# A change to a kernel

A Trainium2 kernel in raw Bass. Each change is traced through the code before it is run; then its result is given, and at the end why.

## The inputs

From the reference program:

~~~python
D_MODEL = 1024
BATCH = 1
SEQ = 256
DEPTH = 2
D_MIX = D_MODEL
MLA_HEADS = 4
MLA_NOPE = 128
MLA_ROPE = 64
MLA_V = 128
Q_LORA = 384
KV_LORA = 256
ROPE_BASE = 10000.0
Q_BLOCK = 128
MLA_W = MLA_HEADS * MLA_V
POOL_WINDOWS = (2, 4, 8, 16)
POOL_GROUPS = 4
POOL_CH = 64
POOL_W = POOL_GROUPS * POOL_CH
M_HEADS = 4
M_HEAD_DIM = 64
M_W = M_HEADS * M_HEAD_DIM
M_CONV = 4
M_CHUNK = 64
D_FF = 2816
FFN_CONV = 3
LN_EPS = 1e-5
RMS_EPS = 1e-6
ALPHA = (2 * DEPTH) ** 0.25
BETA = (8 * DEPTH) ** -0.25
IN_SIZES = (Q_LORA, KV_LORA, MLA_ROPE, POOL_W, M_W, M_W, M_W, M_HEADS, M_HEADS)
D_IN = Q_LORA + KV_LORA + MLA_ROPE + POOL_W + 3 * M_W + 2 * M_HEADS
CHUNK = 64
N_PREV_CHUNKS = 8
BAND = (N_PREV_CHUNKS + 1) * CHUNK
BAND_PAD = N_PREV_CHUNKS * CHUNK
D_CONV = D_MODEL // 2
D_ATT = D_MODEL - D_CONV
D_MIX_2 = D_CONV + D_ATT
HEAD_DIM = 64
N_HEADS = D_ATT // HEAD_DIM
CONV_WIDTH = 31
MAX_REL = 128
N_REL = 2 * MAX_REL + 1
D_IN_COLS = 2 * D_CONV + 3 * D_ATT
N_EXPERTS = 8
def setup_inputs(seed=0):
    out = dict(first_inputs(seed))
    for name, value in second_inputs(seed + 1).items():
        if name != "x":
            out[name + "_2"] = value
    return out
def setup_inputs(seed=0):
    import zlib
    import numpy as np
    out = dict(_drawn_inputs(seed))
    spreads = {}
    factors = {'g_qn': 8.0,
     'g_kvn': 8.0,
     's_pool': 8.0,
     'b_mconv': 8.0,
     'b_i': 8.0,
     'g_mh': 8.0,
     'b_fconv': 4.993,
     'norm_mix_g_2': 8.0,
     'norm_ffn_g_2': 3.49,
     'conv_b_2': 5.883,
     'conv_ln_g_2': 8.0,
     'conv_ln_b_2': 8.0,
     'q_norm_g_2': 8.0,
     'k_norm_g_2': 8.0,
     'moe_b_router_2': 31.698}
    for name, (base, spread) in spreads.items():
        noise = np.random.default_rng([zlib.crc32(name.encode()), seed]).standard_normal(out[name].shape)
        drawn = base * np.exp(spread * noise) if base else spread * noise
        out[name] = __import__('jax').numpy.asarray(drawn.astype(out[name].dtype))
    for name, factor in factors.items():
        out[name] = (out[name] * factor).astype(out[name].dtype)
    return out
~~~

## The kernel

This version passes the check below. Parts that the changes do not touch are left out, as marked.

~~~python
from contextlib import ExitStack
import concourse.bass as bass
import numpy as np
from concourse import mybir
F32 = mybir.dt.float32
F32R = mybir.dt.float32r
I32 = mybir.dt.int32
U32 = mybir.dt.uint32
ALU = mybir.AluOpType
ACT = mybir.ActivationFunctionType
AX_X = mybir.AxisListType.X
S = 256
D = 1024
DEPTH = 2
ALPHA = (2 * DEPTH) ** 0.25
FF = 2816
NJ = FF // 128
# ... lines 18 to 38 left out
for _l in range(DEPTH):
    _fields += [(f"g_qn{_l}", 3), (f"g_kvn{_l}", 2), (f"s_pool{_l}", 2), (f"w_mconv{_l}", 8), (f"b_mconv{_l}", 2),
                (f"b_i{_l}", 1), (f"b_f{_l}", 1), (f"g_mh{_l}", 2), (f"ln1_g{_l}", 8), (f"ln1_b{_l}", 8),
                (f"ln2_g{_l}", 8), (f"ln2_b{_l}", 8), (f"w_fconv{_l}", 3 * NJ), (f"b_fconv{_l}", NJ),
# ... lines 43 to 52 left out
    def up(self, *names):
        self.n += 1
        for name in names:
            self.value[name] = self.n
        return self.sem, 1
# ... lines 58 to 80 left out
    def wait_ge(self, sem, value):
        if value > self.seen.get(sem.name, 0):
            self.seen[sem.name] = value
            self.eng.wait_ge(sem, value)
class Norm:
    def __init__(self, name, src, kt, about, eps, ready, before, direct=2, sq="ACT"):
        self.name, self.src, self.kt, self.about, self.eps = name, src, kt, about, eps
        self.ready, self.before, self.direct, self.sq = ready, before, direct, sq
def build(nc, t, dense=False):
    with ExitStack() as ctx:
        def sb(name, shape, dt=F32):
            return ctx.enter_context(nc.sbuf_tensor(name, shape, dt))
        def sem(name):
            return ctx.enter_context(nc.semaphore(name))
        ring_t = sb("ring", [128, NSLOT, SLOT])
        xT = sb("xT", [128, 8, S])
        hT_at = -(-nc.sbuf_base // 32) * 32
        hT = sb("hT", [128, 8, S])
        XC = sb("XC", [128, 8, S])
        SQ = sb("SQ", [128, 8, S])
        assert nc.sbuf_base == hT_at + 4 * 3 * 2048
        RS = sb("RS", [128, 3, S])
        RSTD = sb("RSTD", [128, 3, S])
        assert nc.sbuf_base == hT_at + 4 * (3 * 2048 + 6 * S)
        cst_at = -(-nc.sbuf_base // 32) * 32
        cst = sb("cst", [128, CST_N])
        vec = sb("vec", [128, VEC_N])
        HH_at = -(-nc.sbuf_base // 32) * 32
        HH = sb("HH", [128, 8, S], F32R)
        HL = sb("HL", [128, 8, S], F32R)
        assert nc.sbuf_base == HH_at + 4 * 2 * 2048
        whi = sb("whi", [128, NHALF, HALF], F32R)
        wlo = sb("wlo", [128, NHALF, HALF], F32R)
        side_at = -(-nc.sbuf_base // 32) * 32
        side = sb("side", [128, 3072])
        assert nc.sbuf_base == side_at + 4 * 3072
        side_2 = sb("side_2", [128, 1024])
        assert nc.sbuf_base == side_at + 4 * 4096
        modT = sb("modT", [128, DEPTH, 48])
        amod = sb("amod", [128, 2, 8])
        cact = sb("cact", [128, 8])
        small = sb("small", [128, 128])
        icnt = sb("icnt", [128, 1], I32)
        idx8 = sb("idx8", [128, 2, 8], U32)
        AREN = 14336
        base = -(-nc.sbuf_base // 32) * 32
        arena = sb("arena", [128, AREN])
# ... lines 128 to 134 stand in the diff
              [nc.alloc_sbuf_tensor_at("xg_hh", [128, 8, 2, 128], F32R, offset=HH_at),
               nc.alloc_sbuf_tensor_at("xg_ht", [128, 8, 2, 128], F32R, offset=hT_at)]]
        PSEL = nc.alloc_sbuf_tensor_at("psel", [128, 2, NE, 128], F32R, offset=hT_at + 4 * 2048)
        YSL = nc.alloc_sbuf_tensor_at("ysl", [128, 1024], F32R, offset=hT_at + 4 * 4096)
        extra_at = [hT_at + 4 * (2 * 2048 + 1024), cst_at + 4 * (-(-CST_HEAD // 8) * 8)]
        assert 4 * (-(-CST_HEAD // 8) * 8 + 2048) <= 4 * CST_N
        EXTRA = [[nc.alloc_sbuf_tensor_at(f"extra_{x}{i}", [128, 1024], F32R, offset=at_ + 4096 * (x == "lo"))
                  for i, at_ in enumerate(extra_at)] for x in ("hi", "lo")]
        HSH = [over(f"hsh{i}", 12288 + 512 * i, 4, 128) for i in range(2)]
        HSL = [over(f"hsl{i}", 13312 + 512 * i, 4, 128) for i in range(2)]
        PS = [ctx.enter_context(nc.psum_tensor(f"bank{i}", [128, 512], F32)) for i in range(8)]
        ring_2 = nc.alloc_sbuf_tensor_at("ring_2", [128, 2, 2048], F32, offset=side_at)
        side_in = [side[:, 1024 * i:1024 * i + 1024] for i in range(2)]
        side_acc = [side[:, 2048:3072], side_2[:, :]]
        s_slot = [sem(f"slot_{i}") for i in range(NSLOT + 2)]
        s_side = [sem(f"ada_in_{i}") for i in range(2)]
        s_cst, s_cst2, s_vec, s_x, s_x2, s_out = (sem(n) for n in ("cst_in", "cst2_in", "vec_in", "x_in", "x2_in", "out_stored"))
        s_bias = [sem(f"bias_in_{i}") for i in range(DEPTH)]
        s_moe = sem("moe_lo")
        p_w, p_norm, p_lstm, p_mla, p_mod, p_att, p_rout = (
            Signal(sem(n)) for n in ("weights_used", "norm_sums", "lstm_products", "mla_products", "mod_sums",
                                     "att_products", "route_products"))
        a_hi, a_norm, a_proj, a_lstm, a_mla, a_mix, a_ffn, a_mod, a_att, a_rout = (
            Signal(sem(n)) for n in ("weights_hi", "norm_act", "proj_out", "lstm_act", "mla_act", "mix_hi", "ffn_act",
                                     "mod_act", "att_act", "route_act"))
        v_lo, v_norm, v_proj, v_lstm, v_mla, v_mix, v_res, v_ffn, v_mod, v_tap, v_att, v_rout, v_win = (
            Signal(sem(n)) for n in ("weights_lo", "norm_dve", "proj_dve", "lstm_dve", "mla_dve", "mix_lo", "residual",
                                     "ffn_dve", "mod_dve", "taps_dve", "att_dve", "route_dve", "windows"))
        g_pad, g_mod = (
            Signal(sem(n)) for n in ("pads", "mod_pool"))
        r_w, r_mm, r_hi, r_act, r_vec = (Signal(sem(n)) for n in ("routed_used", "routed_products", "routed_hi", "routed_act",
                                                                  "routed_dve"))
        d_w, d_mm, d_hi, d_act, d_vec = (Signal(sem(n)) for n in ("dense_used", "dense_products", "dense_hi", "dense_act",
                                                                  "dense_dve"))
        moe_lo = {"r": Signal(s_moe), "d": Signal(s_moe)}
        signals = [p_w, p_norm, p_lstm, p_mla, p_mod, p_att, p_rout, a_hi, a_norm, a_proj, a_lstm, a_mla, a_mix, a_ffn, a_mod,
                   a_att, a_rout, v_lo, v_norm, v_proj, v_lstm, v_mla, v_mix, v_res, v_ffn, v_mod, v_tap, v_att, v_rout, v_win, g_pad,
                   g_mod, r_w, r_mm, r_hi, r_act, r_vec, d_w, d_mm, d_hi, d_act, d_vec,
                   moe_lo["r"], moe_lo["d"]]
        def C(name):
            o, w = CST[name]
            return cst[:, o:o + w]
        def W(name, i=0, n=None):
            o, w = VEC[name]
            return vec[:, o + i:o + i + (n or 1)]
        ident, ones = C("ident"), C("ones")
# ... lines 181 to 205 left out
        for l in range(DEPTH):
# ... lines 207 to 219 left out
            for j in range(NJ):
                chunk(("w_up", l, j), t["w_up"][l, j], (8, 256), "col" if j else None)
            for m in range(8):
                for c in range(2):
                    chunk(("w_down", l, m, c), t["w_down"][l, m, c], (11, 128), "k")
        for l in range(DEPTH):
# ... lines 226 to 229 left out
            if l == 0:
                for j in range(NJ):
                    chunk(("ffn_gu", j), t["ffn_gu"][j], (8, 256), "col" if j else None)
                for m in range(8):
                    for c in range(2):
                        chunk(("ffn_down", m, c), t["ffn_down"][m, c], (11, 128), "k")
# ... lines 236 to 238 left out
        for n in range(len(seq) + 1):
# ... lines 240 to 243 left out
            if n > 0:
                for c in range(2):
                    chunk(("down", *seq[n - 1], c), t["moe_down"][seq[n - 1][0], seq[n - 1][1], c], (2, 1024), "k")
# ... lines 247 to 305 left out
        li, fp, nab, ee, lf, Bc, aa, MM = (xT[0:4, i, :] for i in range(8))
# ... lines 307 to 313 left out
        GC = [arena[:, 2 * NJ * S + S * i:2 * NJ * S + S * i + S] for i in range(3)]
# ... lines 315 to 324 left out
        places += [hT[:, i // 2, 128 * (i % 2):128 * (i % 2) + 128] for i in range(16)]
# ... lines 326 to 332 left out
        HNH, HNL = over("hnh", 0, 2, 1024), flat(HL[:, :, :]).rearrange("p (i c) -> p i c", i=2)
        SELT = over("selt", ar.at, NE, S)
# ... lines 335 to 337 left out
        YSH = over("ysh", ar.at, 1024)
# ... lines 339 to 352 left out
        def after_out(l):
            return lambda k: v_res("out", l, k)
        def after_down(l):
            return lambda k: v_res("down", l, k)
        N = {}
        N["ln0"] = Norm("ln0", xT, 8, True, "eps5", x_in, None)
        N["ln1", 0] = Norm(("ln1", 0), xT, 8, True, "eps5", after_out(0), "ln0")
        N["ln2", 0] = Norm(("ln2", 0), xT, 8, True, "eps5", after_down(0), ("ln1", 0))
        N["ln1", 1] = Norm(("ln1", 1), xT, 8, True, "eps5", after_out(1), ("ln2", 0))
        N["ln2", 1] = Norm(("ln2", 1), xT, 8, True, "eps5", after_down(1), ("ln1", 1))
        N["rms0", 0] = Norm(("rms0", 0), xT, 8, False, "eps6", lambda k: a_norm(("ln2", 1), "dst", k), ("ln2", 1), direct=8,
                            sq="DVE")
        N["cln", 0] = Norm(("cln", 0), CA, 4, True, "eps6", lambda k: conv_made(0, k), ("rms0", 0), direct=4)
        N["rms1", 0] = Norm(("rms1", 0), xT, 8, False, "eps6", lambda k: v_res("out2", 0, k), ("cln", 0))
        N["rms0", 1] = Norm(("rms0", 1), xT, 8, False, "eps6", lambda k: v_res("down2", k), ("rms1", 0))
        N["cln", 1] = Norm(("cln", 1), CA, 4, True, "eps6", lambda k: conv_made(1, k), ("rms0", 1), direct=4)
        N["rms1", 1] = Norm(("rms1", 1), xT, 8, False, "eps6", lambda k: v_res("out2", 1, k), ("cln", 1))
# ... lines 370 to 376 left out
        BANK = {}
        def pe_program(pe):
# ... lines 379 to 389 left out
            def mm(out, lhsT, rhs, start, stop):
                return pe.matmul(out, lhsT, rhs, start=start, stop=stop, skip_group_check=True)
            def mm3(out, a, b, start, stop):
                mm(out, a[0], b[0], start, False)
                mm(out, a[0], b[1], False, False)
                return mm(out, a[1], b[0], False, stop)
# ... lines 396 to 439 left out
            def pair_whole(key, until):
                n = CH[key]
                b = take(*key, until=until)
                w = raw_tile(n)
                pe.wait_ge(*ARRIVED[n])
                for k in range(8):
                    pe.wait_ge(*whole_h(k))
                    for m in range(2):
                        tm = mm(b[:, S * m:S * m + S], w[:, k, 128 * m:128 * m + 128], hT[:, k, :], k + m == 0, k == 7)
                tm.then_inc(*p_w.up(("raw", n), (*key, 0), (*key, 1)))
            def pair(key, src, until):
                n = CH[key]
                b = take(*key, until=until)
                for m in range(2):
                    w = half(n, m)
                    for k in range(8):
                        pe.wait_ge(*ready_h(src, k))
                        tm = mm3(b[:, S * m:S * m + S], [x[:, k, :] for x in w], H(k), k == 0, k == 7)
                    tm.then_inc(*p_w.up(("half", n, m), (*key, m)))
            def pair_by_tiles(key, src, until):
                n = CH[key]
                b = take(*key, until=until)
                held.add(BANK[key])
                for m in range(2):
                    w = half(n, m)
                    for k in range(8):
                        pe.wait_ge(*ready_h(src, k))
                        tm = mm3(b[:, S * m:S * m + S], [x[:, k, :] for x in w], H(k), k == 0, k == 7)
                        if k == 7:
                            tm.then_inc(*p_w.up(("half", n, m), (*key, m)))
                        yield
                held.discard(BANK[key])
            def single(key, made, until, order=(4, 5, 6, 7, 0, 1, 2, 3)):
                n = CH[key]
                for m in range(2):
                    b = take(*key, m, until=until(m))
                    w = half(n, m)
                    for i, k in enumerate(order):
                        pe.wait_ge(*made(k))
                        tm = mm3(b[:, 0:S], [x[:, k, :] for x in w], H(k), i == 0, i == 7)
                    tm.then_inc(*p_w.up(("half", n, m), (*key, m)))
            def downs(key, m, until, beside):
                b = take(*key, m, until=until)
                n = 0
                for c in range(2):
                    at_ = CH[(*key, m, c)]
                    beside()
                    for i in range(2):
# ... lines 488 to 494 stand in the diff
                b = take(*name, until=until)
                pe.wait_ge(*waits)
                mm(b[:, 0:S], ones, diag, True, True).then_inc(*p_mla.up(name))
            def modulation():
                for _ in range(11):
                    yield
                for l in range(DEPTH):
                    for g in range(6):
                        b = take("mod", l, g, until=[(v_mod, "mod", l, g)])
                        pe.wait_ge(*v_mod("acc", 8 * (6 * l + g) + 7))
                        for j in range(8):
                            tm = mm(b[:, j:j + 1], side_acc[g % 2][:, 128 * j:128 * j + 128], ones[:, 0:1], True, True)
                        tm.then_inc(*p_mod.up(("mod", l, g)))
                        for _ in range(8):
                            yield
                while True:
                    yield
            mod = modulation()
            for k in range(8):
                norm_tile(N["ln0"], k)
            busy(4, "start")
            norm_finish(N["ln0"])
            for l in range(DEPTH):
                src = IN[l]
                pair_whole(("w_in", l, 1), [(a_proj, "cqs0", l)])
                pair(("w_in", l, 2), src, [(a_proj, "xp1", l)])
                pair(("w_in", l, 3), src, [(a_proj, "ckvs", l)])
                def sums(name, squares, ks, until):
                    b = take(*name, until=until)
                    pe.wait_ge(*squares)
                    for k in ks:
                        for i in range(2):
                            tm = mm(b[:, i:i + 1], SQ[:, k, 128 * i:128 * i + 128], ones[:, 0:1], i == 0 and k == ks[0],
                                    k == ks[-1])
                    tm.then_inc(*p_mla.up(name))
                sums(("q_sums", l), a_proj("cqs1", l), (0, 1, 2), [(a_mla, "dev_q", l)])
                pair(("w_in", l, 4), src, [(v_proj, "rot", l, "kr")])
                sums(("kv_sums", l), a_proj("ckvs", l), (4, 5), [(a_mla, "dev_kv", l)])
                spread(("q1", l), RS[:, 1, :], [(v_mla, "cq", l)], v_mla("diag", l, 0))
                n = CH["w_v", l]
                bb = [take("v", l, i, until=[(a_lstm, "xv", l, i)]) for i in range(2)]
                for h_ in range(2):
                    w = half(n, h_)
                    for i in range(2):
                        for k in range(4):
                            kk = 4 * h_ + k
                            tm = mm3(bb[i][:, 0:264], H(kk, 128 * i, 128 * i + 128), [x[:, k, :] for x in w], kk == 0, kk == 7)
# ... lines 542 to 545 left out
                for h_ in range(2):
                    w = half(n, h_)
                    for k in range(4):
                        kk = 4 * h_ + k
                        tm = mm3(b[:, 0:S], [x[:, k, :] for x in w], H(kk), kk == 0, kk == 7)
# ... lines 551 to 618 left out
                for h in range(4):
                    b = take("selh", l, h, until=[(v_lstm, "ex1", l, h)])
                    pe.wait_ge(*v_lstm("M", l))
                    mm(b[:, 0:S], C("selh")[:, 128 * h:128 * h + 128], xT[:, 7, :], True, True).then_inc(*p_lstm.up(("selh", l, h)))
# ... lines 623 to 656 left out
                def out_first(ks):
                    for m in range(2):
                        if m not in bo:
                            bo[m] = take("w_out", l, 0, m, until=[(v_res, "out", l, m)])
                        w = half(n0, m)
                        for k in ks:
                            pe.wait_ge(*v_mix("mix", l, k))
                            tm = mm3(bo[m][:, 0:S], [x[:, k, :] for x in w], H(k), k == 4, k == 7)
# ... lines 665 to 682 left out
                for c in range(4):
                    if c > 0:
                        single(("w_out", l, c), lambda k: v_mix("mix", l, k), lambda m: [(v_res, "out", l, 2 * c + m)],
# ... lines 686 to 689 left out
                for j in range(NJ):
                    if j == 0:
                        pair_whole(("w_up", l, 0), [(v_ffn, "gated", "w_down", l, 0)])
                    else:
                        pair(("w_up", l, j), ("ln1", l), [(v_ffn, "gated", "w_down", l, j)])
                    next(mod)
                for m in range(8):
                    downs(("w_down", l), m, [(v_res, "down", l, m)], lambda: next(mod) if m < 7 else None)
# ... lines 698 to 700 left out
            for l in range(DEPTH):
# ... lines 702 to 706 left out
                def rows_of(x, bb, cs=range(2)):
                    for c in cs:
                        n = CH["w_in2", l, 4 + 2 * x + c]
                        for h_ in range(2):
                            w = half(n, h_)
                            for i in range(2):
                                for k in range(2):
                                    kk = 4 * c + 2 * h_ + k
                                    tm = mm3(bb[i][:, :], H(kk, 128 * i, 128 * i + 128), [z[:, k, :] for z in w], kk == 0,
# ... lines 716 to 785 left out
                bout = take("w_out2", l, 0, until=[(v_res, "out2", l, 1)])
                turn = [0]
                def half_out(m, ks):
                    w = half(n0, m)
                    for k in ks:
                        pe.wait_ge(*v_mix("mix2", l, k))
                        tm = mm3(bout[:, S * m:S * m + S], [x[:, k, :] for x in w], H(k), m == 0 and k == 4, k == 3)
# ... lines 793 to 799 left out
                for c in range(1, 4):
                    single(("w_out2", l, c), lambda k: v_mix("mix2", l, k), lambda m: [(v_res, "out2", l, 2 * c + m)])
# ... lines 802 to 804 left out
                for j in range(NJ):
                    if j == 0:
                        pair_whole(("ffn_gu", 0), [(v_ffn, "gated", "ffn_down", 0)])
                    else:
                        pair(("ffn_gu", j), ("rms1", 0), [(v_ffn, "gated", "ffn_down", j)])
                    next(mod)
                for m in range(8):
                    downs(("ffn_down",), m, [(v_res, "down2", m)], lambda: next(mod) if m < 7 else None)
# ... lines 813 to 816 left out
            for k in range(8):
                pe.wait_ge(*whole_h(k))
                for i in range(2):
                    tm = mm(b[:, 8 * i:8 * i + 8], hT[:, k, 128 * i:128 * i + 128], w[:, k, :], k + i == 0, k == 7)
            tm.then_inc(*p_w.up(("raw", n), ("router",)))
            for i in range(2):
                for g in range(2):
                    b = take("hn", i, g, until=[(v_rout, "hnl", i, g)])
                    for k in range(4):
                        tm = pe.transpose(b[:, 128 * k:128 * k + 128], hT[:, 4 * g + k, 128 * i:128 * i + 128], ident)
# ... lines 827 to 847 left out
        def act_program(a):
# ... lines 849 to 899 left out
            affine(N["ln0"], hT, lambda k: W("ln0_g", k), lambda k: W("ln0_b", k))
            for l in range(DEPTH):
# ... lines 902 to 1018 left out
                affine(N["ln1", l], hT, lambda k: W(f"ln1_g{l}", k), lambda k: W(f"ln1_b{l}", k))
                def middle(key, j):
                    a.wait_ge(*v_ffn("gated", *key, j))
                    a.activation(MIDH[:, j, :], GC[j % 3], ACT.Copy).then_inc(*a_ffn.up(("mid", *key, j)))
                for j in range(NJ):
                    two_ahead(CH["w_up", l, j])
                    gc, b = GC[j % 3], PS[BANK["w_up", l, j]]
                    if j >= 3:
                        a.wait_ge(*v_ffn("mid", "w_down", l, j - 3))
                    a.wait_ge(*p_w("w_up", l, j, 1))
                    a.activation(gc, b[:, S:512], ACT.Identity, bias=W(f"b_fconv{l}", j),
                                 scale=W(f"w_fconv{l}", 2 * NJ + j)).then_inc(*a_ffn.up(("tap", l, j)))
                    a.wait_ge(*v_ffn("conv", l, j))
                    a.activation(gc, gc, ACT.Silu).then_inc(*a_ffn.up(("silu", "w_down", l, j)))
                    if j > 0:
                        middle(("w_down", l), j - 1)
# ... lines 1035 to 1037 left out
                middle(("w_down", l), NJ - 1)
                for m in range(8):
                    for c in range(2):
                        two_ahead(CH["w_down", l, m, c])
# ... lines 1042 to 1044 left out
                if l == 0:
                    affine(N["ln2", 0], hT, lambda k: W("ln2_g0", k), lambda k: W("ln2_b0", k))
                else:
                    affine(N["ln2", 1], xT, lambda k: W("ln2_g1", k), lambda k: W("ln2_b1", k), then=True)
            def rms_modulated(which, l):
# ... lines 1050 to 1053 left out
                affine(s, hT, lambda k: amod[:, which, k:k + 1], lambda k: modT[:, l, sh + k:sh + k + 1],
                       then=(which, l) == (1, 1))
            for l in range(DEPTH):
# ... lines 1057 to 1154 left out
                def middle2(j):
                    a.wait_ge(*v_ffn("gated", "ffn_down", j))
                    a.activation(MIDH[:, j, :], GC[j % 3], ACT.Copy).then_inc(*a_ffn.up(("mid", "ffn_down", j)))
                for j in range(NJ):
                    two_ahead(CH["ffn_gu", j])
                    if j >= 3:
                        a.wait_ge(*v_ffn("mid", "ffn_down", j - 3))
                    a.wait_ge(*p_w("ffn_gu", j, 1))
                    a.activation(GC[j % 3], PS[BANK["ffn_gu", j]][:, S:512], ACT.Silu).then_inc(
                        *a_ffn.up(("silu", "ffn_down", j)))
                    if j > 0:
                        middle2(j - 1)
                middle2(NJ - 1)
                for m in range(8):
                    for c in range(2):
                        two_ahead(CH["ffn_down", m, c])
# ... lines 1171 to 1189 left out
        def dve_program(v):
# ... lines 1191 to 1255 left out
            def low_parts(s):
                for k in range(0, 8, 2):
                    v.wait_ge(*a_norm(s.name, "hh", k + 1))
                    v.tensor_tensor(HL[:, k:k + 2, :], hT[:, k:k + 2, :], HH[:, k:k + 2, :].bitcast(F32), ALU.subtract).then_inc(
# ... lines 1260 to 1323 left out
            for l in range(DEPTH):
# ... lines 1325 to 1396 left out
                v.tensor_tensor(P1[:, :, 16:272], P1[:, :, 16:272], XP[:, :, 16:272], ALU.subtract).then_inc(*v_win.up(("py", l)))
# ... lines 1398 to 1456 left out
                for p in range(2):
                    b = PS[BANK["hmT", l]]
                    v.wait_ge(*p_lstm("hmT", l))
                    v.wait_ge(*a_proj("xo", l))
                    v.scalar_tensor_tensor(RAW[:, 6 + p, :], b[:, S * p:S * p + S], W(f"g_mh{l}", p), XO[:, p, :], ALU.mult,
                                           ALU.mult).then_inc(*v_lstm.up(("gated", l, p)))
                for p in range(2):
                    v.wait_ge(*v_lstm("gated", l, p))
                    low_of_mix(6 + p, RAW[:, 6 + p, :], ("mix", l, 6 + p))
                for c in range(4):
                    if c < 3:
                        ahead(CH["w_out", l, c])
                    for m in range(2):
                        n = 2 * c + m
                        if n == 7:
                            ahead(CH["w_out", l, 3])
                        v.wait_ge(*p_w("w_out", l, c, m))
                        v.scalar_tensor_tensor(xT[:, n, :], hT[:, n, :], ALPHA, PS[BANK["w_out", l, c, m]][:, 0:S], ALU.mult,
                                               ALU.add).then_inc(*v_res.up(("out", l, n)))
                        for k in () if n == 0 else (0, 1) if n == 1 else (n,):
                            norm_tile(N["ln1", l], k)
                norm_finish(N["ln1", l])
                low_parts(N["ln1", l])
                def gated(key, bank, j):
                    gc, b = GC[j % 3], PS[BANK[bank]]
                    v.wait_ge(*a_ffn("silu", *key, j))
                    v.tensor_tensor(gc, gc, b[:, 0:S], ALU.mult).then_inc(*v_ffn.up(("gated", *key, j)))
                    v.wait_ge(*a_ffn("mid", *key, j))
                    v.tensor_tensor(MIDL[:, j, :], gc, MIDH[:, j, :].bitcast(F32), ALU.subtract).then_inc(
                        *v_ffn.up(("mid", *key, j)))
                for j in range(NJ):
                    two_ahead(CH["w_up", l, j])
                    gc, b = GC[j % 3], PS[BANK["w_up", l, j]]
                    v.wait_ge(*a_ffn("tap", l, j))
                    for s in (1, 2):
                        if s == 2:
                            v.wait_ge(*v_ffn("conv1", l, j))
                        v.scalar_tensor_tensor(gc[:, s:S], b[:, S:512 - s], W(f"w_fconv{l}", (2 - s) * NJ + j), gc[:, s:S],
                                               ALU.mult, ALU.add).then_inc(*v_ffn.up(("conv1" if s == 1 else "conv", l, j)))
                    if j > 0:
                        gated(("w_down", l), ("w_up", l, j - 1), j - 1)
                    next(mod)
                gated(("w_down", l), ("w_up", l, NJ - 1), NJ - 1)
                for m in range(8):
                    for c in range(2):
                        two_ahead(CH["w_down", l, m, c])
# ... lines 1503 to 1510 stand in the diff
                if l == 0:
                    low_parts(N["ln2", 0])
                else:
                    for k in range(8):
                        norm_tile(N["rms0", 0], k)
            def rms_modulated(which, l):
                s = N["rms0" if which == 0 else "rms1", l]
                sc = 8 if which == 0 else 32
                v.wait_ge(*v_mod("mod", l, 5))
                v.wait_ge(s_vec, 16)
                v.scalar_tensor_tensor(amod[:, which, :], modT[:, l, sc:sc + 8], 1.0,
                                       W("nmix%d" % l if which == 0 else "nffn%d" % l, 0, 8), ALU.add, ALU.mult).then_inc(
                    *v_norm.up((s.name, "amod")))
                norm_finish(s)
                if (which, l) != (1, 1):
                    low_parts(s)
            def gated_residual(l, which, m, b, name):
                o = 16 if which == 0 else 40
                v.scalar_tensor_tensor(xT[:, m, :], b, modT[:, l, o + m:o + m + 1], xT[:, m, :], ALU.mult, ALU.add).then_inc(
                    *v_res.up(name))
            for l in range(DEPTH):
                rms_modulated(0, l)
                gates_done = set()
                def taps(*tiles):
                    at = [0] * len(tiles)
                    while at != [n for _, n in tiles]:
                        for i, (m, n) in enumerate(tiles):
                            s = at[i]
                            if s == n or m not in gates_done:
                                continue
                            at[i] += 1
                            if s == 0:
                                v.wait_ge(*v_att("z", l, m))
                                v.tensor_scalar(CA[:, m, :], Z[:, m, :], W(f"conv_w{l}", 31 * m + 30), W(f"conv_b{l}", m),
                                                ALU.mult, ALU.add).then_inc(*v_tap.up(("tap", l, m, 0)))
                            else:
                                v.wait_ge(*v_tap("tap", l, m, s - 1))
                                v.scalar_tensor_tensor(CA[:, m, s:S], Z[:, m, 0:S - s], W(f"conv_w{l}", 31 * m + 30 - s),
                                                       CA[:, m, s:S], ALU.mult, ALU.add).then_inc(
                                    *v_tap.up(("tap", l, m, s), *([("conv", l, m)] if s == 30 else [])))
                            yield
                both = taps((0, 31), (1, 31))
                def convolve(n):
                    for _ in range(n):
                        next(both, None)
                def gate(c):
# ... lines 1557 to 1596 left out
                convolve(TAPS - 4)
                ahead(CH["w_in2", l, 7])
                convolve(TAPS)
                unit_heads(1)
                ahead(CH["w_in2", l, 8])
                soften((0, 1, 2))
                ahead(CH["w_in2", l, 9])
                soften((3, 4, 5))
                ends[5]()
                convolve(62)
                for m in range(4):
                    norm_tile(N["cln", l], m)
                for p in range(4):
                    low_of_mix(4 + p, PS[BANK["pv2", l, p]][:, 0:S], ("mix2", l, 4 + p))
                norm_finish(N["cln", l])
                for m in range(4):
                    low_of_mix(m, XC[:, m, :], ("mix2", l, m))
                ahead(CH["w_out2", l, 0])
                for c in range(4):
                    if 0 < c < 3:
                        ahead(CH["w_out2", l, c])
                    for m in range(2):
                        if (c, m) == (3, 1):
                            split(first_moe, (0,)) if l else ahead(CH["w_out2", l, c])
                        if c == 0:
                            b = PS[BANK["w_out2", l, 0]][:, S * m:S * m + S]
                            v.wait_ge(*p_w("w_out2", l, 0, 1))
                        else:
                            b = PS[BANK["w_out2", l, c, m]][:, 0:S]
                            v.wait_ge(*p_w("w_out2", l, c, m))
                        gated_residual(l, 0, 2 * c + m, b, ("out2", l, 2 * c + m))
                        norm_tile(N["rms1", l], 2 * c + m)
                rms_modulated(1, l)
                if l == 1:
                    split(first_moe, (1,))
                    break
                for j in range(NJ):
                    two_ahead(CH["ffn_gu", j])
                    if j > 0:
                        gated(("ffn_down",), ("ffn_gu", j - 1), j - 1)
                    next(mod)
                gated(("ffn_down",), ("ffn_gu", NJ - 1), NJ - 1)
                for m in range(8):
                    for c in range(2):
                        two_ahead(CH["ffn_down", m, c])
# ... lines 1642 to 1647 stand in the diff
                for g in range(2):
                    h = slice(512 * g, 512 * g + 512)
                    v.wait_ge(*a_rout("hn", i, g))
                    v.tensor_tensor(HNL[:, i, h], PS[BANK["hn", i, g]][:, :], HNH[:, i, h].bitcast(F32), ALU.subtract).then_inc(
                        *v_rout.up(("hnl", i, g)))
            v.wait_ge(*p_w("router",))
            v.tensor_tensor(lg, PS[BANK["router",]][:, 0:16].rearrange("p (i e) -> p i e", i=2),
                            W("brout", 0, 8).unsqueeze(1).broadcast_to([128, 2, 8]), ALU.add).then_inc(*v_rout.up(("lg",)))
            v.wait_ge(*v_rout("lg"))
            for i in range(2):
                v.max(mx8[:, i, :], lg[:, i, :]).then_inc(*v_rout.up(("max", i)))
                v.wait_ge(*v_rout("max", i))
                v.max_index(idx8[:, i, :], mx8[:, i, :], lg[:, i, :]).then_inc(*v_rout.up(("index", i)))
            v.tensor_tensor(dif, mx8[:, :, 1], mx8[:, :, 0], ALU.subtract).then_inc(*v_rout.up(("dif",)))
            v.wait_ge(*v_rout("index", 1))
            v.tensor_copy(ixf, idx8[:, :, 0:2]).then_inc(*v_rout.up(("ixf",)))
            v.wait_ge(*a_rout("ex"))
            v.tensor_scalar(wden, ex, 1.0, None, ALU.add).then_inc(*v_rout.up(("den",)))
            v.wait_ge(*v_rout("den"))
            v.reciprocal(w0, wden).then_inc(*v_rout.up(("w0",)))
            v.wait_ge(*v_rout("w0"))
            v.tensor_tensor(w1, ex, w0, ALU.mult).then_inc(*v_rout.up(("w1",)))
            for i in range(2):
                v.wait_ge(*v_rout("ixf"))
                if i:
                    v.wait_ge(*v_rout("msk", 0))
                v.tensor_scalar(msk[:, i, :], iota[:, 0:8], ixf[:, i, 0:1], None, ALU.is_equal).then_inc(*v_rout.up(("first", i)))
                v.tensor_scalar(oh, iota[:, 0:8], ixf[:, i, 1:2], None, ALU.is_equal).then_inc(*v_rout.up(("second", i)))
                v.wait_ge(*v_rout("second", i))
                v.wait_ge(*v_rout("w1"))
                v.tensor_scalar(oh1, oh, w1[:, i:i + 1], None, ALU.mult).then_inc(*v_rout.up(("weight1", i)))
                v.wait_ge(*v_rout("weight1", i))
                v.scalar_tensor_tensor(cmb[:, i, :], msk[:, i, :], w0[:, i:i + 1], oh1, ALU.mult, ALU.add).then_inc(
                    *v_rout.up(("cmb", i)))
                v.wait_ge(*v_rout("cmb", i))
                v.tensor_tensor(msk[:, i, :], msk[:, i, :], oh, ALU.add).then_inc(*v_rout.up(("msk", i)))
            low_of_rows(0)
            b = PS[BANK["counts",]]
            v.wait_ge(*p_rout("counts"))
            v.scalar_tensor_tensor(pos, b[:, 0:16].rearrange("p (i e) -> p i e", i=2), 1.0, msk, ALU.add, ALU.mult).then_inc(
                *v_rout.up(("pos1",)))
            v.wait_ge(*v_rout("pos1"))
            v.tensor_scalar(pos, pos, -1.0, None, ALU.add).then_inc(*v_rout.up(("pos",)))
            v.reduce_max(cmx, b[:, 16:24], AX_X).then_inc(*v_rout.up(("cmx",)))
            v.wait_ge(*v_rout("cmx"))
# ... lines 1693 to 1697 left out
        def pool_program(g):
# ... lines 1699 to 1703 left out
            for l in range(DEPTH):
                for k in range(8):
                    g.wait_ge(*(a_norm(("ln2", 1), "dst", k) if l == 0 else v_res("down2", k)))
                g.dma_start(S2, t["bias2"][l].rearrange("p (u c) -> p u c", u=6)).then_inc(s_bias[l], 16)
        def sp_program(sp):
            for s, lo in ((s_x, 0), (s_x2, 4)):
                sp.dma_start(xT[:, lo:lo + 4, :], t["xT"][:, lo:lo + 4, :]).then_inc(s, 16)
# ... lines 1711 to 1719 left out
            def steps_behind(key):
                if key[0] in ("w_up", "ffn_gu"):
                    return key[-1] > 1 and (key[0] != "w_up" or key[-2:] != (0, 2))
                if key[0] in ("w_down", "ffn_down"):
# ... lines 1724 to 1746 left out
        def stage(n):
            at = first_moe + 6 * n - (2 if n > 0 else 0)
            up = 2 if n < len(seq) else 0
            return {"gate": range(at, at + up), "up": range(at + up, at + 2 * up),
                    "down": range(at + 2 * up, at + 2 * up + (2 if n > 0 else 0))}
        steps = range(len(seq) + 1)
        END = NFB - 1
        def pe_routed(pe, tail):
# ... lines 1755 to 1764 left out
            def mm(out, lhsT, rhs, start, stop):
                return pe.matmul(out, lhsT, rhs, start=start, stop=stop, skip_group_check=True)
            def mm3(out, a, b, start, stop):
                mm(out, a[0], b[0], start, False)
                mm(out, a[0], b[1], False, False)
                return mm(out, a[1], b[0], False, stop)
# ... lines 1771 to 1797 left out
            def hidden(n, kind):
# ... lines 1799 to 1802 left out
                for c, ch in enumerate(stage(n)[kind]):
                    for h in range(2):
# ... lines 1805 to 1807 left out
                        for k in range(2):
                            kk = 4 * c + 2 * h + k
                            tm = mm3(PS[i][:, :], [x[:, kk, e % 2, :] for x in XG[e // 2 % 2]], [x[:, k, :] for x in w],
# ... lines 1811 to 1825 left out
            def down(n):
# ... lines 1827 to 1830 left out
                for c, ch in enumerate(stage(n + 1)["down"]):
                    for k in range(2):
                        w = half(ch, k)
                        pe.wait_ge(*r_vec("hst", n))
                        for h in range(2):
                            tm = mm3(PS[4 + h][:, :], (HSH[n % 2][:, 2 * c + k, :], HSL[n % 2][:, 2 * c + k, :]),
                                     [x[:, 0, 512 * h:512 * h + 512] for x in w], f == 0 and c + k == 0, f == END and c + k == 2)
                        tm.then_inc(*r_w.up(("half", ch, k), ("down", n)))
# ... lines 1839 to 1851 left out
            for n in steps:
# ... lines 1853 to 1868 left out
                if n > 0:
                    down(n - 1)
            scatter(NE - 1, range(4))
        def act_routed(a):
# ... lines 1873 to 1883 left out
            for n in steps:
# ... lines 1885 to 1892 left out
                if n > 0:
                    a.wait_ge(*r_mm("turn", n - 1))
                    if n >= 3:
                        a.wait_ge(*r_w("down", n - 3))
# ... lines 1897 to 1907 left out
                if n > 0:
                    for ch in stage(n)["down"]:
                        ahead(ch)
                    e, f = seq[n - 1]
                    if f == END:
                        a.wait_ge(*r_w("down", n - 1))
# ... lines 1914 to 1918 left out
            for g in range(4):
                a.wait_ge(*r_vec("out", g))
                a.dma_start(t["out"][:, 2 * g:2 * g + 2, :], xT[:, 2 * g:2 * g + 2, :]).then_inc(s_out, 16)
        def dve_routed(v):
# ... lines 1923 to 1943 left out
            def add_out(m, rows):
                return v.scalar_tensor_tensor(xT[:, m, :], rows, modT[:, 1, 40 + m:41 + m], xT[:, m, :], ALU.mult, ALU.add)
# ... lines 1946 to 1948 left out
            for n in steps:
# ... lines 1950 to 1978 left out
                if n > 0:
                    for ch in stage(n)["down"]:
                        ahead(ch)
                    e, f = seq[n - 1]
                    if f == END:
                        v.wait_ge(*r_w("down", n - 1))
# ... lines 1985 to 1995 left out
        def pe_everywhere(pe, tail):
            def mm3(out, a, b, start, stop):
                for n, (x, y) in enumerate(((0, 0), (0, 1), (1, 0))):
                    tm = pe.matmul(out, a[x], b[y], start=start and n == 0, stop=stop and n == 2, skip_group_check=True)
                return tm
# ... lines 2001 to 2007 left out
            for n in steps:
                if n < len(seq):
                    for x, kind in enumerate(("gate", "up")):
                        for c, ch in enumerate(stage(n)[kind]):
                            for h in range(2):
                                w = half(ch, h)
                                for i in range(2):
                                    until(tail[2 * x + i] if n == 0 else [(d_vec, "ht" if x == 0 else "hs", n - 1, i)])
                                    for k in range(2):
                                        kk = 4 * c + 2 * h + k
                                        tm = mm3(PS[2 * x + i][:, :], H(kk, 128 * i, 128 * i + 128), [z[:, k, :] for z in w],
# ... lines 2019 to 2025 left out
                if n > 0:
                    e, f = seq[n - 1]
                    for c, ch in enumerate(stage(n)["down"]):
                        for k in range(2):
                            w = half(ch, k)
                            for i in range(2):
                                pe.wait_ge(*d_vec("ht", n - 1, i))
                                for h in range(2):
                                    if f == 0:
                                        until([(d_vec, "acc", e - 1, i, h)] if e > 0 else tail[4 + 2 * i + h])
                                    tm = mm3(PS[4 + 2 * i + h][:, :], [z[:, i, 2 * c + k, :] for z in HTP[(n - 1) % 2]],
                                             [z[:, 0, 512 * h:512 * h + 512] for z in w], f == 0 and c + k == 0,
                                             f == END and c + k == 2)
                            tm.then_inc(*d_w.up(("half", ch, k), ("down", n - 1)))
# ... lines 2040 to 2047 left out
        def act_everywhere(a):
# ... lines 2049 to 2052 left out
            for k in range(0, 8, 2):
                a.activation(HH[:, k:k + 2, :], hT[:, k:k + 2, :], ACT.Copy).then_inc(*d_hi.up(("hh", k)))
            for n in steps:
                if n < len(seq):
# ... lines 2057 to 2059 left out
                    for i in range(2):
# ... lines 2061 to 2065 left out
                        if n >= 2:
                            a.wait_ge(*d_w("down", n - 2))
                        a.activation(HTP[n % 2][0][:, i, :, :].rearrange("p k s -> p (k s)"), PS[i][:, :], ACT.Copy).then_inc(
                            *d_hi.up(("ht", n, i)))
                if n > 0:
                    for ch in stage(n)["down"]:
                        ahead(ch)
            for g in range(4):
                a.wait_ge(*d_vec("out", g))
                a.dma_start(t["out"][:, 2 * g:2 * g + 2, :], xT[:, 2 * g:2 * g + 2, :]).then_inc(s_out, 16)
        def dve_everywhere(v):
# ... lines 2077 to 2080 left out
            for k in range(0, 8, 2):
                v.wait_ge(*d_hi("hh", k))
                v.tensor_tensor(HL[:, k:k + 2, :], hT[:, k:k + 2, :], HH[:, k:k + 2, :].bitcast(F32), ALU.subtract).then_inc(
                    *d_vec.up(("hl",)))
            for n in steps:
# ... lines 2086 to 2096 left out
                if n > 0:
                    for ch in stage(n)["down"]:
                        ahead(ch)
                    e, f = seq[n - 1]
                    if f == END:
                        for i in range(2):
                            for h in range(2):
                                dst, src = HN[:, i, 512 * h:512 * h + 512], PS[4 + 2 * i + h][:, :]
                                v.wait_ge(*d_w("down", n - 1))
# ... lines 2106 to 2113 left out
            for g in range(4):
                for m in range(2):
                    k = 2 * g + m
                    v.wait_ge(*d_mm("back", g))
                    v.scalar_tensor_tensor(xT[:, k, :], PS[g][:, S * m:S * m + S], modT[:, 1, 40 + k:41 + k], xT[:, k, :],
# ... lines 2119 to 2227 left out
def layout(x):
    out = {"cst": constants(), "vec": vectors(x), "xT": x["x"][0].T.reshape(8, 128, S).transpose(1, 0, 2)}
# ... lines 2230 to 2253 left out
    up = x["w_up"].reshape(DEPTH, D, 2, NJ, 128).transpose(0, 1, 3, 2, 4).reshape(DEPTH, D, 2 * FF)
# ... lines 2255 to 2257 left out
    out["w_down"] = np.stack([downs(x["w_down"][l]) for l in range(DEPTH)])
# ... lines 2259 to 2272 left out
    gu = np.stack([x["ffn_w_up_2"][0].reshape(D, NJ, 128), x["ffn_w_gate_2"][0].reshape(D, NJ, 128)], axis=2)
    out["ffn_gu"] = by_k(gu.reshape(D, 2 * FF), 256)
    out["ffn_down"] = downs(x["ffn_w_down_2"][0])
# ... lines 2276 to 2280 left out
LEAD = {"cst": 0, "vec": 0, "xT": 0, "w_in": 2, "w_xp": 1, "w_v": 1, "w_uq": 2, "w_uk": 1, "w_uv": 1, "w_mqk": 1, "w_out": 2,
        "w_up": 2, "w_down": 3, "w_ada": 3, "w_in2": 2, "w_out2": 2, "bias2": 1, "ffn_gu": 1, "ffn_down": 2,
        "w_router": 0, "moe_gate": 3, "moe_up": 3, "moe_down": 3}
def program(nc, shapes, dense=False):
# ... lines 2285 to 2287 left out
    t["xT"] = t["xT"].rearrange("p (k s) -> p k s", k=8)
# ... lines 2289 to 2306 left out
~~~

## The check

Each version is built for the chip and then run in the instruction-level simulator with its race detector on. The run must end, and the outputs must be finite and agree with the reference within bounds. A version can fail by a data race, a semaphore race, a deadlock, NaN or inf, wrong values, a read of memory that it has not written, or a refusal by the build. The simulator fills memory that was never written with NaN and refuses most reads of bytes that still belong to an earlier tile. The race detector takes semaphore waits and drains, with what follows from them, as order. Queue order serves between TensorE's matmuls and transposes, except in the row-tile case below; on another engine it does not order a compute instruction's write after an earlier compute instruction's read, whatever the distance. It also counts as data races, when nothing orders them, two engines on one PSUM bank and 32-partition quadrant, reads included; two matmuls from different row tiles of one tiling mode into one bank and quadrant; and two Pool instructions in which different Q7 cores both read or both write the same 16 partitions, the cores being counted from each operand's start partition. A wait on an engine's compute instruction covers its earlier compute instructions. Most reads of SBUF or PSUM bytes last written under another tensor's name are refused, padding included.

## Change 1, to the kernel above

~~~diff
--- before.py
+++ after.py
@@ -128,7 +128,8 @@
         assert nc.sbuf_base == base + 4 * AREN
         def over(name, at, *shape):
             return nc.alloc_sbuf_tensor_at(name, [128, *shape], F32R, offset=base + 4 * at)
-        MIDH, MIDL = over("midh", 0, NJ, S), over("midl", NJ * S, NJ, S)
+        MID2 = over("mid2", 0, 2, NJ, S)
+        MIDH, MIDL = MID2[:, 0, :, :], MID2[:, 1, :, :]
         XGH = [over(f"xgh{i}", 8192 + 1024 * i, 8, 128) for i in range(2)]
         XGL = [over(f"xgl{i}", 10240 + 1024 * i, 8, 128) for i in range(2)]
         XG = [[over(f"xg{i}", 8192 + 2048 * i, 8, 2, 128) for i in range(2)],
@@ -488,7 +489,11 @@
                         w = half(at_, i)
                         for k in range(w[0].shape[1]):
                             pe.wait_ge(*v_ffn("mid", *key, n))
-                            tm = mm3(b[:, 0:S], [x[:, k, :] for x in w], (MIDH[:, n, :], MIDL[:, n, :]), n == 0, n == NJ - 1)
+                            if m < 7:
+                                mm(b[:, :], w[0][:, k, :], MID2[:, :, n, :], n == 0, n == NJ - 1)
+                                tm = mm(b[:, 0:S], w[1][:, k, :], MIDH[:, n, :], False, n == NJ - 1)
+                            else:
+                                tm = mm3(b[:, 0:S], [x[:, k, :] for x in w], (MIDH[:, n, :], MIDL[:, n, :]), n == 0, n == NJ - 1)
                             n += 1
                         tm.then_inc(*p_w.up(("half", at_, i), (*key, m, c, i)))
             def spread(name, diag, until, waits):
@@ -1503,8 +1508,15 @@
                         if m < 7:
                             next(mod)
                     v.wait_ge(*p_w("w_down", l, m, 1, 1))
-                    v.scalar_tensor_tensor(xT[:, m, :], hT[:, m, :], ALPHA, PS[BANK["w_down", l, m]][:, 0:S], ALU.mult,
-                                           ALU.add).then_inc(*v_res.up(("down", l, m)))
+                    b = PS[BANK["w_down", l, m]]
+                    if m < 7:
+                        v.scalar_tensor_tensor(xT[:, m, :], hT[:, m, :], ALPHA, b[:, S:512], ALU.mult, ALU.add).then_inc(
+                            *v_res.up(("down_lo", l, m)))
+                        v.wait_ge(*v_res("down_lo", l, m))
+                        v.tensor_tensor(xT[:, m, :], xT[:, m, :], b[:, 0:S], ALU.add).then_inc(*v_res.up(("down", l, m)))
+                    else:
+                        v.scalar_tensor_tensor(xT[:, m, :], hT[:, m, :], ALPHA, b[:, 0:S], ALU.mult, ALU.add).then_inc(
+                            *v_res.up(("down", l, m)))
                     for k in () if m == 0 else (0, 1) if m == 1 else (m,):
                         norm_tile(N["ln2", l], k)
                 norm_finish(N["ln2", l])
@@ -1642,6 +1654,9 @@
                         if m < 7:
                             next(mod)
                     v.wait_ge(*p_w("ffn_down", m, 1, 1))
+                    if m < 7:
+                        gated_residual(0, 1, m, PS[BANK["ffn_down", m]][:, S:512], ("down2_lo", m))
+                        v.wait_ge(*v_res("down2_lo", m))
                     gated_residual(0, 1, m, PS[BANK["ffn_down", m]][:, 0:S], ("down2", m))
                     norm_tile(N["rms0", 1], m)
             def low_of_rows(i):
~~~

### Trace

1. The hunks, in order.
- Hunk 1: `MIDH` and `MIDL` become views of one F32R tensor `mid2` of shape [128, 2, 22, 256] at arena offset 0.
- Hunk 2: in `downs`, for m < 7, `mm3` is replaced by a 512-column matmul into `b[:, :]` with moving operand `MID2[:, :, n, :]`, plus a 256-column matmul into `b[:, 0:S]`. m = 7 keeps `mm3`. It touches the bank from `take(*key, m)` and semaphore `p_w`.
- Hunk 3: the `w_down` residual on VectorE is split in two for m < 7, with a new `v_res` name `("down_lo", l, m)` and a wait on it. It touches `xT[:, m]`, `hT[:, m]` and both halves of the bank.
- Hunk 4: the `ffn_down` residual gets an extra `gated_residual` on `[:, S:512]` for m < 7, with name `("down2_lo", m)` and a wait.

2. Space and placement. NJ = 2816 / 128 = 22, so NJ·S = 5632 elements. `mid2` covers arena elements 0 to 11263. Index 0 is 0 to 5631, the old `midh`, and index 1 is 5632 to 11263, the old `midl`. `GC` starts at `2 * NJ * S` = 11264, so nothing new overlaps, and no allocation grows.

3. Do views behave like the old handles? Uses are `MIDH[:, j, :]` as ScalarE output, `MIDL[:, j, :]` as VectorE output, `MIDH[:, j, :].bitcast(F32)` as input, and `MIDH[:, n, :]` and `MIDL[:, n, :]` as moving operands. Each resolves to 256 contiguous F32R elements at offset 256·j or 5632 + 256·j, the same addresses and dtype as before.

4. Who writes the bytes under the name `mid2` before a read? `middle` and `middle2` write `MIDH[:, j, :]` for j = 0 to 21, and `gated` writes `MIDL[:, j, :]`. Both now carry the name `mid2`. The matmul for row n follows `pe.wait_ge(*v_ffn("mid", *key, n))`. That increment sits on the `MIDL` write, which itself follows `v.wait_ge(*a_ffn("mid", *key, j))`, so both halves of row n are written by then. `MID2[:, :, n, :]` reads exactly those two 256-element runs and no padding. Any other use of `MIDH` or `MIDL` would lie in the lines left out.

5. Legality of the new matmul. The moving pattern is partitions, then step 5632 count 2, then step 1 count 256: 512 elements. The Trainium skill, "TensorE: Matmul & The Clock Gate", gives 128×512 as the moving maximum for all dtypes. The output is 512 fp32 columns, 2 KiB, one whole bank of `[128, 512]`. The step of 5632 elements is below the 32768 at which the 16-bit step field overflows, and it is shorter than the row of 11264, so it stays inside the partition. The stationary `w[0][:, k, :]` is the same 128-column F32R operand as before. The output is flat [128, 512] against a moving operand of [128, 2, 256]; the element counts agree, and whether the builder wants equal ranks is not shown by the printed lines.

6. Accumulation bits, m = 0. The Trainium skill, "PSUM — Partial Sum Buffer", states that a first matmul clears the written bits over the whole bank on the quadrants it writes, then sets them on its own columns.
- n = 0: the wide matmul has start true, clears the bank, and writes columns 0–255 with whi·MIDH and 256–511 with whi·MIDL. All bits are set. The narrow one has start false and adds wlo·MIDH to columns 0–255.
- n = 11 (first row of chunk c = 1): both add.
- n = 21: both add with stop true. That page states the last flag has no effect on the bits, and `mm` passes `skip_group_check=True`, so two stops in one bank change nothing.
Columns 0–255 end as Σ(whi·MIDH + wlo·MIDH) and columns 256–511 as Σ whi·MIDL. Together they are the three terms of `mm3`: `a[0]b[0]`, `a[0]b[1]`, `a[1]b[0]`.

7. Is the upper half of the bank free? `take` returns a whole `PS` bank: `pair` writes `b[:, S * m:S * m + S]` for both m from a single `take`. `beside()` runs `next(mod)` inside the open group, and `modulation` takes a bank and starts groups in `b[:, j:j + 1]`. Were that the same bank, its start would clear the bits of columns 0–255 in the old code as well as the new, since the clear covers the bank whichever columns are written. The body of `take` is left out. The new code adds no `take`, so the bank sequence is unchanged.

8. Release of the weights and signal to VectorE. `tm` is the narrow matmul, the last issued. A wait on it covers the earlier wide one under the check's rule, so `("half", at_, i)` still frees both `w[0]` and `w[1]`, and `p_w("w_down", l, m, 1, 1)` covers all 512 columns. The number of `p_w` increments is unchanged.

9. Hunk 3 on VectorE, m = 0 to 6. After `v.wait_ge(*p_w("w_down", l, m, 1, 1))`, the first instruction writes xT[m] = ALPHA·hT[m] + upper half. The second reads xT[m], a same-engine read after write, closed by `v.wait_ge(*v_res("down_lo", l, m))`. Each has one PSUM input only. The first takes the place of the old write to `xT[:, m, :]` behind the same waits, so the ordering against earlier readers of xT[m] is kept. For m = 7 the original instruction runs, matching `mm3`, and the unwritten upper half is not read.

10. Bank release. `until=[(v_res, "down", l, m)]` names the second instruction, which comes after the read of `b[:, S:512]` and covers it. For `ffn_down`, `(v_res, "down2", m)` does likewise.

11. Semaphore values. `up` raises `self.n` and stores it per name, so later values shift by 7 after each of the three loops, 21 in total. In layer 0, `down_lo` 0 and `down` 0 are consecutive counts. Every printed wait on `v_res` goes by name, for example `after_down` and `v_res("down2", k)` in `pool_program` and in `N["rms0", 1]`. Only VectorE increments `v_res`. The new waits name increments issued one instruction earlier on the same queue, so no cycle forms. No wait was removed.

12. Hunk 4 values. `gated_residual` computes xT = b·mod + xT. Two passes give xT + mod·upper + mod·lower, which equals mod·(sum) + xT up to fp32 rounding. The in-place second pass is ordered by `v.wait_ge(*v_res("down2_lo", m))`. `norm_tile(N["rms0", 1], m)` is ready on `("down2", m)`, the final value.

13. Weighing. No race, unwritten read or lost term was found. The remaining risk is a build refusal of the two-run F32R moving operand against a flat output, which the printed lines do not show. The riskiest new access is the read of `MID2[:, :, n, :]`, closed by `pe.wait_ge(*v_ffn("mid", *key, n))`. The version is expected to pass.

Verdict before the run: it passes the check (chance of passing: 82 in 100).

### Result

The version passed the check.

## Why change 1 passed

A near version read memory that it had not written, or went out of bounds:

~~~text
RuntimeError: Attempt to read data for sbuf tensor mid2_51 (id: 30) accessed memory that's potentially conflicting with
  - midh_49 (line 130, 
~~~

From that version to this one:

~~~diff
--- before.py
+++ after.py
@@ -129,6 +129,6 @@
         def over(name, at, *shape):
             return nc.alloc_sbuf_tensor_at(name, [128, *shape], F32R, offset=base + 4 * at)
-        MIDH, MIDL = over("midh", 0, NJ, S), over("midl", NJ * S, NJ, S)
         MID2 = over("mid2", 0, 2, NJ, S)
+        MIDH, MIDL = MID2[:, 0, :, :], MID2[:, 1, :, :]
         XGH = [over(f"xgh{i}", 8192 + 1024 * i, 8, 128) for i in range(2)]
         XGL = [over(f"xgl{i}", 10240 + 1024 * i, 8, 128) for i in range(2)]
~~~

The change could most easily have broken at the new moving operand `MID2[:, :, n, :]`, which reads the high and low rows through one tensor. The rule comes from the check: most reads of bytes last written under another tensor's name are refused. The line `MIDH, MIDL = MID2[:, 0, :, :], MID2[:, 1, :, :]` keeps it right. The ScalarE writes in `middle` and `middle2` and the VectorE write in `gated` all land under `mid2`, the name the matmul reads.

The near version kept `over("midh", 0, NJ, S), over("midl", NJ * S, NJ, S)` beside `over("mid2", 0, 2, NJ, S)`. The addresses are identical: elements 0 to 5631 and 5632 to 11263. The writes went under `midh` and `midl`, and the read went under `mid2`. The message names a read of `mid2_51` in conflict with `midh_49`; the message as printed names no instruction, and the reader is likely the wide matmul at m = 0, n = 0, the first printed read of `mid2`.

The other risks are closed in the code. `pe.wait_ge(*v_ffn("mid", *key, n))` orders both halves of row n. `n == 0` on the 512-column matmul opens the whole bank once. The waits on `"down_lo"` and `"down2_lo"` order the two passes over `xT[:, m, :]`. Behaviour on the chip: not run.

The trace in hindsight. Step 4 decided it: every printed writer of `MIDH` and `MIDL` carries the name `mid2`, the point on which the near version failed.

The pass settles the doubt of steps 5 and 13: the build accepted the two-run F32R moving operand against a flat [128, 512] output. It also settles, for the simulator, the points that rested on left-out lines: other uses of `MIDH` and `MIDL` (step 4), the body of `take` and the bank given to `modulation` (step 7), the `until` release of the upper half (step 10), and unprinted waits on `v_res` after the shift of 21 counts (step 11).

To carry over. When a change reads adjacent aliased SBUF tensors through one new wider tensor at the same offset, check that every write that comes last on those bytes before the read is moved to views of the new tensor; equal addresses do not satisfy the check's rule on names.
